# A change to a kernel

A Trainium2 kernel in Tile. Each change is traced through the code before it is run; then its result is given, and at the end why.

## The inputs

From the reference program:

~~~python
D_MODEL = 1024
BATCH = 1
SEQ = 256
DEPTH = 1
GRID_W = 64
CTX_LEN = 256
MLA_HEADS = 8
MLA_NOPE = 64
MLA_ROPE = 32
MLA_QK = MLA_NOPE + MLA_ROPE
MLA_V = 64
Q_LORA = 384
KV_LORA = 256
NA_HEADS = 8
NA_DIM = 64
NA_WIN_H = 8
NA_WIN_W = 16
MIX_WIDTH = MLA_HEADS * MLA_V + NA_HEADS * NA_DIM
Q_COLS = Q_LORA + NA_HEADS * NA_DIM
KV_COLS = KV_LORA + MLA_ROPE + 2 * NA_HEADS * NA_DIM
N_GROUPS = 4
EXPERTS_PER_GROUP = 4
N_EXPERTS = N_GROUPS * EXPERTS_PER_GROUP
TOP_K_IN_GROUP = 2
D_EXPERT = 512
Q_BLOCK = 128
ROPE_THETA = 10000.0
NORM_EPS = 1e-6
MASK_VALUE = -1e30
CHUNK = 64
MEM_LEN = 256
CONV_DIM = D_MODEL
CONV_WIDTH = 3
SB_HEADS = 16
SB_HEAD_DIM = 64
SB_DIM = SB_HEADS * SB_HEAD_DIM
SB_BLOCK = 128
X_HEADS = 4
X_HEAD_DIM = 256
X_DIM = X_HEADS * X_HEAD_DIM
N_BRANCH = 3
D_FF = 4 * D_MODEL
EPS = 1e-6
IN_SPLITS = [CONV_DIM, CONV_DIM, CONV_DIM, SB_DIM, SB_DIM, SB_DIM, X_DIM, N_BRANCH * D_MODEL]
IN_COLS = int(sum(IN_SPLITS))
_drawn_inputs = setup_inputs
def setup_inputs(seed=0):
    out = dict(first_inputs(seed))
    for name, value in second_inputs(seed + 1).items():
        if name != "x":
            out[name + "_2"] = value
    return out
def setup_inputs(seed=0):
    import zlib
    import numpy as np
    out = dict(_drawn_inputs(seed))
    spreads = {}
    factors = {'norm_attn_g': 8.0,
     'norm_ffn_g': 4.568,
     'q_a_norm_g': 8.0,
     'kv_a_norm_g': 8.0,
     'na_rel_bias': 4.199,
     'b_router_group': 7.813,
     'b_router_expert': 8.0,
     'g_mix_2': 2.999,
     'g_mem_2': 8.0,
     'q_norm_g_2': 8.0,
     'k_norm_g_2': 8.0,
     'g_mlp_2': 13.015}
    for name, (base, spread) in spreads.items():
        noise = np.random.default_rng([zlib.crc32(name.encode()), seed]).standard_normal(out[name].shape)
        drawn = base * np.exp(spread * noise) if base else spread * noise
        out[name] = __import__('jax').numpy.asarray(drawn.astype(out[name].dtype))
    for name, factor in factors.items():
        out[name] = (out[name] * factor).astype(out[name].dtype)
    return out
~~~

## The kernel

This version passes the check below. Parts that the changes do not touch are left out, as marked.

~~~python
from collections import deque
from contextlib import ExitStack
import numpy as np
import concourse.bass as bass
import concourse.tile as tile
from concourse import mybir
F32 = mybir.dt.float32
F32R = mybir.dt.float32r
BF = mybir.dt.bfloat16
I32 = mybir.dt.int32
AF = mybir.ActivationFunctionType
OP = mybir.AluOpType
AX = mybir.AxisListType
# ... lines 14 to 27 left out
C_ID, C_U, C_COS, C_SIN, C_NAM, C_IOTA, C_LT = 0, 128, 256, 288, 320, 384, 448
NC_ = 464
def host_consts():
# ... lines 31 to 35 left out
    for t in range(2):
        pos = p + 128 * t
# ... lines 38 to 48 left out
def prep(inp):
    f = {k: np.asarray(v) for k, v in inp.items()}
    a = {}
    a["consts"] = host_consts()
    a["pk"] = np.zeros((128, 128), np.float32)
    a["pk"][:NPK] = np.concatenate([f[n].reshape(r, 128) for n, r in _PK])
    f4 = f["norm_ffn_g"].reshape(2, 128, 4).transpose(0, 2, 1)
    a["pk"][PKC["norm_ffn_g"][0]:PKC["norm_ffn_g"][0] + 8] = f4.reshape(8, 128)
    rb = f["na_rel_bias"][0]
    pad = np.zeros((8, 15, 128), rb.dtype)
    pad[:, :, 48:79] = rb[:, :, ::-1]
    a["relpad"] = pad
    a["wr"] = np.ascontiguousarray(np.concatenate([f["w_router_group"][0], f["w_router_expert"][0]], axis=1))
    a["br"] = np.ascontiguousarray(np.concatenate([f["b_router_group"], f["b_router_expert"]], axis=1))
    a["bmod"] = np.ascontiguousarray(f["b_mod"].reshape(12, 512)[[0, 6, 4, 1, 7, 5, 2, 8, 10, 3, 9, 11]].reshape(4, 3, 512))
    a["fng"] = np.ascontiguousarray(f["final_norm_g"].reshape(1, 1024))
    a["x"], a["ctx"], a["mem"] = f["x"][0], f["ctx"][0], f["mem_2"][0]
    for n in ["w_mod", "w_in", "w_uq", "w_ukv", "w_out", "w_gate", "w_up", "w_down", "w_in_2", "w_conv_out_2",
              "w_sb_out_2", "w_mem_kv_2", "w_x_out_2", "w_out_2", "w_up_2", "w_down_2"]:
        a[n] = f[n][0]
    return {k: np.ascontiguousarray(v) for k, v in a.items()}
class Job:
    def __init__(self, pieces, n, lhs=None, evac=None, acc=None, start=True, stop=True, rhs=None, width=256):
        self.pieces, self.n, self.lhs, self.evac, self.acc = pieces, n, lhs, evac, acc
        self.start, self.stop, self.rhs, self.width = start, stop, rhs, width
def body(tc, d, out, dbg=None, stop=None):
    nc = tc.nc
    V, A, G, T = nc.vector, nc.scalar, nc.gpsimd, nc.tensor
    es = ExitStack()
    cp = es.enter_context(tc.tile_pool(name="cst", bufs=1))
    sp = es.enter_context(tc.tile_pool(name="slots", bufs=1))
    pp = es.enter_context(tc.tile_pool(name="ps", bufs=4, space=bass.MemoryType.PSUM))
    dp = es.enter_context(tc.tile_pool(name="dram", bufs=1, space=bass.MemoryType.DRAM))
# ... lines 82 to 85 left out
    def take(shape, dt=F32, name="t"):
        assert free, ("no slot for", name, [o[1].name if hasattr(o[1], "name") else o[2] for o in owner.values()])
        i = free.popleft()
        uid[0] += 1
        t = sp.tile(shape, dt, name=f"{name}_{uid[0]}", tag=f"s{i}")
        owner[id(t)] = (i, t, name)
        return t
    def give(*ts):
        for t in ts:
            free.append(owner.pop(id(t))[0])
    def bank(tag="b"):
        uid[0] += 1
        return pp.tile([128, 512], F32, name=f"{tag}_{uid[0]}", tag=tag)
# ... lines 99 to 101 left out
    def pump():
        while plan and len(loaded) < lim[0] and len(free) > lim[1]:
            load_next()
    def keep(n):
        lim[:] = [99, n]
        pump()
    def load_next():
        key, shape, src = plan.popleft()
        t = take(shape, F32, "raw")
        loaded[key] = t
# ... lines 112 to 115 left out
    def raw(key):
        while key not in loaded:
            assert plan, key
            load_next()
        return loaded[key]
    def raw_done(key):
        give(loaded.pop(key))
# ... lines 123 to 128 left out
    def plan_w(key, w, K, c0, n, r0=0):
# ... lines 130 to 132 left out
        while k < nk:
            m = min(4, nk - k)
            kk = (key, k)
            plan.append((kk, [128, m, n], kpn(w[r0 + k * 128:r0 + (k + m) * 128, c0:c0 + n])))
            ps.append((kk, m))
            k += m
        return ps
    la = [2]
    flip = [0]
    class Stream:
        def __init__(self):
            self.g = []
            self.prepared = {}
            self.pos = 0
            self.nprep = 0
            self.hold = None
        def add(self, job):
            k = 0
            tot = sum(m for _, m in job.pieces)
            for key, m in job.pieces:
                a = 0
                while a < m:
                    kg = min(2, m - a)
                    self.g.append((job, key, a, k, kg, k == 0, k + kg == tot, a + kg == m))
                    a += kg
                    k += kg
            job.end = len(self.g)
        def prep(self, i):
            job, key, a, k, kg, first, last, done = self.g[i]
            r = raw(key)
            s = take([128, 2, kg, job.n], F32R, "split")
            src = r[:, a:a + kg, :]
            flip[0] += 1
            if flip[0] % 4 == 0:
                V.tensor_copy(s[:, 0], src)
            else:
                A.activation(s[:, 0], src, AF.Copy)
            V.tensor_tensor(s[:, 1], src, s[:, 0].bitcast(F32), op=OP.subtract)
            if done:
                raw_done(key)
                pump()
            self.prepared[i] = s
        def step(self):
            i = self.pos
            end = len(self.g) if self.hold is None else self.hold
            while self.nprep <= min(i + la[0], end - 1):
                self.prep(self.nprep)
                self.nprep += 1
            job, key, a, k, kg, first, last, done = self.g[i]
            s = self.prepared.pop(i)
            if job.rhs is not None:
                self.step_w(job, s, k, kg, first, last)
                give(s)
                pump()
                self.pos += 1
                return
            if first:
                job.accs = job.acc() if job.acc else [bank("acc")[:, :job.n] for _ in job.lhs]
            for m, (hi, lo) in enumerate(job.lhs):
                for kk in range(kg):
                    for j, (x, w) in enumerate(((hi, 0), (lo, 0), (hi, 1))):
                        T.matmul(job.accs[m], x(k + kk), s[:, w, kk, :],
                                 start=job.start and first and kk == 0 and j == 0,
                                 stop=job.stop and last and kk == kg - 1 and j == 2)
                if last and job.evac:
                    job.evac(m, job.accs[m])
# ... lines 199 to 204 stand in the diff
            if first:
                job.accs = job.acc() if job.acc else [bank("acc") for _ in range(nb // per)]
            for b in range(nb):
                bk = job.accs[b // per]
                for hi, lo in job.rhs:
                    o = wd * (b % per)
                    for kk in range(kg):
                        for j, (x, w) in enumerate(((hi, 0), (lo, 0), (hi, 1))):
                            T.matmul(bk[:, o:o + wd], s[:, w, kk, 128 * b:128 * b + 128], x(k + kk),
                                     start=first and b % per == 0 and kk == 0 and j == 0,
                                     stop=last and kk == kg - 1 and j == 2, skip_group_check=True)
                if last and (b + 1) % per == 0:
                    job.evac(b // per, bk)
        def ahead(self, n):
            while self.nprep < min(self.pos + n, len(self.g)):
                self.prep(self.nprep)
                self.nprep += 1
        def run(self, job=None):
            end = job.end if job else len(self.g)
            while self.pos < end:
                self.step()
        def gen(self, job=None):
            end = job.end if job else len(self.g)
            while self.pos < end:
                self.step()
                yield
    S = Stream()
    def lhs_of(hi, lo, toks):
        return [((lambda k, t=t: hi[:, k, t:t + 128]), (lambda k, t=t: lo[:, k, t:t + 128])) for t in toks]
    def interleave(main, *others):
        acc = [0.0] * len(others)
        live = [True] * len(others)
        for _ in main:
            for i, (g, r) in enumerate(others):
                acc[i] += r
                while live[i] and acc[i] >= 1:
                    acc[i] -= 1
                    live[i] = next(g, StopIteration) is not StopIteration
        for i, (g, r) in enumerate(others):
            if live[i]:
                for _ in g:
                    pass
    def interleave_n(main, side, r):
        acc = 0.0
        for _ in main:
            acc += r
            while acc >= 1:
                acc -= 1
                next(side)
    def pipeline(n, stages, lags):
        mx = max(lags)
        for t in range(n + mx):
# ... lines 257 to 259 left out
            yield
    ndbg = [0]
    def dump(name, ap):
        if dbg is not None and name in dbg:
            nc.sync.dma_start(dbg[name], ap)
    cst = cp.tile([128, NC_], F32, name="cst")
    pkr = cp.tile([128, 128], F32, name="pkr")
# ... lines 267 to 269 left out
    nc.sync.dma_start(cst, d["consts"])
    nc.sync.dma_start(pkr, d["pk"])
    ident = cst[:, C_ID:C_ID + 128]
    Um = cst[:, C_U:C_U + 128]
    A.preload_act_table_set("natural_log_exp_and_others")
    br = cp.tile([128, 20], F32, name="br")
    wr = cp.tile([128, 8, 20], F32, name="wr")
# ... lines 277 to 285 left out
    def ld_x(t):
        nc.sync.dma_start(t, d["x"].rearrange("(t p) d -> p t d", p=128))
        nc.sync.dma_start(br, bass.AP(tensor=d["br"].tensor, offset=d["br"].offset, ap=[[0, 128], [1, 20]]))
# ... lines 289 to 293 left out
    def ld_bm(t):
        G.memset(t, 0.0)
# ... lines 296 to 320 left out
    def ld_bias(hh):
        def f(t):
            for r in range(2):
                for h in range(4):
# ... lines 325 to 327 left out
                    G.dma_start(t[64 * r:64 * r + 64, h], src)
# ... lines 329 to 362 left out
    xnd = dp.tile([128, 2, 1024], F32, name="xnd")
# ... lines 364 to 383 left out
    pump()
    ones = cp.tile([128, 128], F32, name="ones")
    V.memset(ones, 1.0)
    junk = [cp.tile([128, 1024], BF, name="junkA", tag="junk")]
    cols = cp.tile([128, NPK], F32, name="cols")
    b = bank()
    T.transpose(b[:, 0:128], pkr, ident)
    V.tensor_copy(cols, b[:, 0:NPK])
    def col(name, i=0, n=None):
        o, r = PKC[name]
        n = r - i if n is None else n
        return cols[:, o + i:o + i + n]
    negL = cp.tile([128, 128], F32R, name="negL")
    V.tensor_scalar(negL, Um, -1.0, None, op0=OP.add)
    onesr = cp.tile([128, 128], F32R, name="onesr")
    V.tensor_scalar(onesr, Um, 0.0, 1.0, op0=OP.mult, op1=OP.add)
    negO = cp.tile([128, 128], F32R, name="negO")
    V.tensor_scalar(negO, Um, 0.0, -1.0, op0=OP.mult, op1=OP.add)
    identb = cp.tile([128, 128], BF, name="identb")
    V.tensor_copy(identb, ident)
    Umb = cp.tile([128, 128], BF, name="Umb")
    V.tensor_copy(Umb, Um)
    onesb = cp.tile([128, 128], BF, name="onesb")
    V.memset(onesb, 1.0)
    maskb = cp.tile([128, 128], BF, name="maskb")
    V.tensor_scalar(maskb, negL.bitcast(F32), 1e30, None, op0=OP.mult)
    def smal(shape, name, dt=F32, bufs=1):
# ... lines 411 to 419 stand in the diff
            for i, c in enumerate(bias):
                h = slice(n // 2 * i, n // 2 * i + n // 2)
                V.tensor_scalar(v[:, h], ss[:, h], 1.0 / D, c, op0=OP.mult, op1=OP.add)
        A.activation(t, v, AF.Ln)
        A.activation(r, t, AF.Exp, scale=-0.5)
        if between:
            between()
        V.tensor_tensor(t, r, r, op=OP.mult)
        V.tensor_tensor(t, t, v, op=OP.mult)
        V.tensor_scalar(t, t, -0.5, 1.5, op0=OP.mult, op1=OP.add)
        V.tensor_tensor(r, r, t, op=OP.mult)
        return r
    def sumsq(acc, src):
        A.activation(junk[0][:, :src.shape[-1]], src, AF.Square, accum_out=acc)
    def trans_bank(srcs, tag="b"):
        bk = bank(tag)
        for i, s in enumerate(srcs):
            p, m = s.shape[0], s.shape[1]
            T.transpose(bk[0:m, i * 128:i * 128 + p], s, ident)
        return bk
    def transposed_pairs(src, nk):
        for kp in range(nk // 2):
            bk = trans_bank([src(tt, 2 * kp + kk) for kk in range(2) for tt in range(2)])
            yield 2 * kp, bk.rearrange("p (k t) -> p k t", k=2)
    def hilo(hi, lo, src, gain=None):
        if gain is None:
            A.activation(hi, src, AF.Copy)
            V.tensor_tensor(lo, src, hi.bitcast(F32), op=OP.subtract)
        else:
            A.activation(hi, src, AF.Copy if isinstance(gain, float) else AF.Identity, scale=gain)
            V.scalar_tensor_tensor(lo, src, gain, hi.bitcast(F32), op0=OP.mult, op1=OP.subtract)
    ssm = smal([128, 2], "ssm")
    def mem_T(src, hi, lo):
        for k0 in range(0, 8, 4):
            bks = [bank(), bank()]
            for kk in (0, 2):
                for k in (kk, kk + 1):
                    for tt in range(2):
                        o = 256 * (k // 2) + 128 * tt
                        T.transpose(bks[k % 2][:, o:o + 128], src[:, tt, (k0 + k) * 128:(k0 + k + 1) * 128], ident)
                for k in (kk, kk + 1):
                    bk = bks[k % 2][:, 256 * (k // 2):256 * (k // 2) + 256]
                    hilo(hi[:, k0 + k], lo[:, k0 + k], bk, col("g_mem_2", k0 + k, 1))
                yield
    memTh, memTl = take([128, 8, 256], F32R, "memTh"), take([128, 8, 256], F32R, "memTl")
    rmem = smal([128, 2], "rmem")
    ktmp = take([128, 2, 1024], F32, "ktmp")
    mkT = take([128, 8, 256], F32, "mkT")
    ssk = [smal([128, 2, 2], f"ssk{c}") for c in range(2)]
    def ev_memk(c):
        def f(m, ps):
            A.activation(ktmp[:, m, 512 * c:512 * c + 512], ps, AF.Identity, scale=rmem[:, m:m + 1])
# ... lines 472 to 474 left out
            if m == 1:
                r = rstd_of(ssk[c].rearrange("p a b -> p (a b)"), 256, f"rk{c}")
# ... lines 477 to 482 left out
    def memk_T(c):
        for k0, bk in transposed_pairs(lambda tt, k: ktmp[:, tt, 512 * c + k * 128:512 * c + k * 128 + 128], 4):
            for kk in range(2):
                A.activation(mkT[:, 4 * c + k0 + kk], bk[:, kk], AF.Identity, scale=col("k_norm_g_2", kk, 1))
    mlhs = lhs_of(memTh, memTl, (0, 128))
    mvt = {0: take([128, 2, 512], F32, "mvt")}
    def ev_memv(c):
        def f(m, ps):
            A.activation(mvt[c][:, m, :], ps, AF.Identity, scale=rmem[:, m:m + 1])
# ... lines 492 to 496 left out
    S.hold = len(S.g)
    la[0] = 1
    for i, _ in enumerate(mem_T(mem, memTh, memTl)):
        if i == 0:
            S.ahead(1)
        else:
            S.step()
    la[0] = 2
    for tt in range(2):
        sumsq(ssm[:, tt:tt + 1], mem[:, tt, :])
    give(mem)
    V.tensor_copy(rmem, rstd_of(ssm, 1024, "rmem0"))
    S.step()
    e16 = smal([128, 16], "e16")
    cc = cols[:, 0:16]
    A.activation(e16, cc, AF.Exp, scale=-1.0)
    V.tensor_scalar(e16, e16, 1.0, None, op0=OP.add)
    V.reciprocal(e16, e16)
    V.tensor_tensor(e16, e16, cc, op=OP.mult)
# ... lines 516 to 564 left out
    for tt in range(2):
# ... lines 566 to 568 left out
    la[0] = 1
    S.step()
    la[0] = 0
    for _ in mr:
# ... lines 573 to 583 left out
    la[0] = 1
# ... lines 585 to 591 left out
    def mod_T():
        for kp in range(4):
            for r, nm, src in ((1, "c", ctxt), (0, "x", xn)):
# ... lines 595 to 601 left out
                hi, lo = [h_of(w, 2 * kp, 256 if nm == "x" else 0, 256, 2) for w in range(2)]
# ... lines 603 to 659 left out
    J_wo = []
    rt = cp.tile([128, 4, 64], F32, name="rt", tag="rt")
    def rope(x1, x2, h, V=V):
# ... lines 663 to 665 left out
        for tt in range(2):
# ... lines 667 to 674 left out
    S.hold = J_nv.end
    for i, _ in enumerate(mod_T()):
# ... lines 677 to 681 left out
    la[0] = 2
# ... lines 683 to 703 left out
    bias = [raw("bias0"), raw("bias1")]
# ... lines 705 to 709 left out
    S.hold = J_ukv[1].end
# ... lines 711 to 720 left out
    a2 = smal([128, 8], "a2")
# ... lines 722 to 726 left out
    def router_const():
        b = bank("acc")
        for k in range(8):
            T.matmul(b[:, 0:20], sh2[:, k:k + 1].to_broadcast([128, 128]), wr[:, k, :], start=(k == 0), stop=(k == 7),
                     skip_group_check=True)
        V.tensor_tensor(br, br, b[:, 0:20], op=OP.add)
# ... lines 733 to 771 left out
    oTh = take([128, 8, 256], F32R, "oTh")
    oTl = take([128, 8, 256], F32R, "oTl")
# ... lines 774 to 778 left out
    def at_s0(i):
        p, j, tt = units[i]
        if p >= 4:
            if j:
                return
            abk[i], abk[i + 1] = bank(), bank()
            for jj in range(2):
                r = slice(64 * jj, 64 * jj + 64)
                T.matmul(abk[i + jj], nqT[r, p - 4, tt * 128:(tt + 1) * 128], nkT[r, p - 4, :], start=True, stop=True)
        else:
            b = abk[i] = bank("acc" if j else "b")
            T.matmul(b, st["qT"][0:96, 2 * p + j, tt * 128:(tt + 1) * 128], kT[p // 2][0:96, (2 * p + j) % 4, :],
                     start=True, stop=True)
    def at_s1(i):
        p, j, tt = units[i]
        b = abk[i]
        if p >= 4:
            bt = bias[(p - 4) // 2][:, 2 * (p % 2) + j, 2 - 2 * tt:6 - 2 * tt, ::-1]
            lv = b[:, 256:512].rearrange("p (e n) -> p e n", e=4)
            V.tensor_tensor(lv, lv, bt, op=OP.add)
        s = sm[:, i % 4]
        V.tensor_reduce(s[:, 0:1], b, AX.X, OP.max, negate=True)
        A.activation(P4[:, i % 4], b, AF.Exp, bias=s[:, 0:1], accum_out=s[:, 1:2])
# ... lines 802 to 807 left out
        p, j, tt = units[i]
# ... lines 809 to 811 left out
    def at_s3(i):
        p, j, tt = units[i]
        if j == 0 or tt == 0:
            return
        b = bank("acc")
        for m in range(4):
            for jj in range(2):
                vv = st["nv"][:, m, (2 * (p - 4) + jj) * 64:(2 * (p - 4) + jj) * 64 + 64] if p >= 4 else \
                    st["v"][:, m, (2 * p + jj) * 64:(2 * p + jj) * 64 + 64]
                T.matmul(b[64 * jj:64 * jj + 64, 0:256], vv, PT[p % 2][:, jj, m, :],
                         start=(m == 0), stop=(m == 3), skip_group_check=True)
        hilo(oTh[:, p], oTl[:, p], b[:, 0:256])
        if p == 7:
            give(nqT, nkT, st["nv"])
# ... lines 826 to 828 left out
            pump()
    gb = {}
    bcb = {}
    def bcast_mm(i, g):
        p = 32 * (2 * i + g)
        acc = bcb[i, g] = bank("b" if i else "acc")
        T.matmul(acc, ones[p:p + 1, :], grow[p:p + 1, :], start=True, stop=True)
    def bcast_rows(i, t):
        for g in range(2):
            bcast_mm(i, g)
            A.activation(t[:, g], bcb[i, g], AF.Copy)
    ss2 = smal([128, 2, 2], "ss2")
    def ev_wo(c):
        def f(m, ps):
            s = slice(512 * c, 512 * c + 512)
            V.tensor_tensor(gb[0][:, 2 + m], ps, gb[0][:, c], op=OP.mult)
            V.tensor_tensor(x[:, m, s], x[:, m, s], gb[0][:, 2 + m], op=OP.add)
            sumsq(ss2[:, m, c:c + 1], x[:, m, s])
        return f
    wol = [((lambda k, t=t: oTh[:, (k + 4) % 8, t:t + 128]), (lambda k, t=t: oTl[:, (k + 4) % 8, t:t + 128]))
           for t in (0, 128)]
    J_wo = [Job(P_wo[c], 512, wol, ev_wo(c)) for c in range(2)]
    for j in J_wo:
        S.add(j)
    side = latents()
    n = 0
    for i, _ in enumerate(pipeline(32, [at_s0, at_s1, at_s1b, at_s2, at_s3], [0, 0, 1, 3, 5])):
        if i < 15:
            while n < 1.6 * (i + 1) and side:
                n += 1
                if next(side, StopIteration) is StopIteration:
                    side = None
        elif side:
            for _ in side:
                pass
            side = None
            lim[:] = [99, 3]
        if i == 31:
            S.hold = len(S.g)
            S.ahead(2)
        if i in (33, 34):
            S.step()
    dump("oTh", oTh.bitcast(F32))
    give(st["qT"], *kT, st["v"], P4, *PT)
    lim[:] = [99, 5]
    gb[0] = take([128, 4, 512], F32, "gb")
    bcast_rows(0, gb[0])
    S.hold = len(S.g)
    S.run(J_wo[0])
    S.step()
    xaT = take([128, 8, 256], F32, "xaT")
    def xa_T(c):
        bks = [bank() for _ in range(2)]
        for tt in range(2):
            for k in range(4):
                o = 256 * (k % 2) + 128 * tt
                T.transpose(bks[k // 2][:, o:o + 128], x[:, tt, 512 * c + k:512 * c + 512:4], ident)
        return bks
    def xa_evac(c, bks):
        for k in range(4):
            bk = bks[k // 2][:, 256 * (k % 2):256 * (k % 2) + 256]
            if k < 2:
                V.tensor_scalar(xaT[:, 4 * c + k], bk, a2[:, 4 * c + k:4 * c + k + 1], None, op0=OP.mult)
            else:
                A.activation(xaT[:, 4 * c + k], bk, AF.Identity, scale=a2[:, 4 * c + k:4 * c + k + 1])
    lgb = bank("acc")
    def logits(c, *tts):
        for tt in tts:
            for k in range(4 * c, 4 * c + 4):
                T.matmul(lgb[:, 20 * tt:20 * tt + 20], xaT[:, k, tt * 128:(tt + 1) * 128], wr[:, k, :],
                         start=(k == 0 and tt == 0), stop=(k == 7), skip_group_check=True)
    G.dma_start(xnd[:, :, 0:512], x[:, :, 0:512])
    xa_evac(0, xa_T(0))
    S.step()
# ... lines 903 to 908 stand in the diff
    def add_x(k, first=False):
        if first:
            yT[k] = bank("acc")
# ... lines 912 to 982 stand in the diff
        D[n] = cp.tile([128, 2, 4, 64], F32R, name=f"D{n}", tag="junk")
        V.tensor_tensor(D[n], iot.to_broadcast([128, 2, 4, 64]), posm[:, :, 4 * n:4 * n + 4, None].to_broadcast([128, 2, 4, 64]),
                        op=OP.is_equal)
    slots_of(0)
    x_lo(xh, xlo, 0, 1)
    t16 = smal([128, 2, 16], "t16")
    ge_ = smal([128, 2, 4], "ge")
    c1 = [smal([128, 2], f"c1_{i}") for i in range(4)]
    V.tensor_scalar(t16, selm, -1.0, -NEG, op0=OP.add, op1=OP.mult)
    V.tensor_reduce(c1[0], lg[:, :, 0:4], AX.X, OP.max)
    V.tensor_tensor(t16, t16, lg[:, :, 4:20], op=OP.add)
    V.tensor_tensor(ge_, lg[:, :, 0:4], c1[0][:, :, None].to_broadcast([128, 2, 4]), op=OP.subtract)
    V.tensor_reduce(c1[1], t16, AX.X, OP.max)
    V.tensor_tensor(t16, t16, c1[1][:, :, None].to_broadcast([128, 2, 16]), op=OP.subtract)
    A.activation(ge_, ge_, AF.Exp)
    A.activation(t16, t16, AF.Exp)
    A.preload_act_table_set("silu_and_others")
    xg = {}
    xh_ = {0: (xh, xlo)}
    def gather(n):
        xh, xlo = xh_[n]
        Dn = [D[n][:, tt].rearrange("p e c -> p (e c)") for tt in range(2)]
        def part(q, bks, i):
            h, tt = (xh, xh, xlo, xlo)[i], i % 2
            for k in range(4):
                T.matmul(bks[k // 2][:, 256 * (k % 2):256 * (k % 2) + 256],
                         h[:, tt, (4 * q + k) * 128:(4 * q + k + 1) * 128], Dn[tt],
                         start=(i == 0 and k % 2 == 0), stop=(i == 3), skip_group_check=True)
        def evac(q, bks):
            for k in range(4 * q, 4 * q + 4):
                bk = bks[(k % 4) // 2][:, 256 * (k % 2):256 * (k % 2) + 256]
                if k in (0, 1, 4, 6):
                    V.tensor_scalar(xg[n][:, k], bk, a2[:, k:k + 1], sh2[:, k:k + 1], op0=OP.mult, op1=OP.add)
                else:
# ... lines 1017 to 1023 stand in the diff
                part(q, bq[q], 3)
                evac(q, bq[q])
            return
        for q in range(2):
            bks = [bank(), bank()]
            for i in range(4):
                part(q, bks, i)
            evac(q, bks)
            yield
    xg[0] = take([128, 8, 256], F32, "xg")
    for _ in gather(0):
        pass
    give(xh, xlo)
    bl = bank()
    T.matmul(bl[:, 0:32], onesb, selc, start=True, stop=True, skip_group_check=True)
    comb = smal([128, 2, 16], "comb")
    V.tensor_reduce(c1[2], ge_, AX.X, OP.add)
    V.tensor_reduce(c1[3], t16, AX.X, OP.add)
    V.tensor_tensor(c1[2], c1[2], c1[3], op=OP.mult)
    V.reciprocal(c1[2], c1[2])
    V.tensor_tensor(comb, t16, c1[2][:, :, None].to_broadcast([128, 2, 16]), op=OP.mult)
    cw3 = smal([128, 2, 16, 3], "cw3", BF)
    crest = smal([128, 2, 16], "crest")
    for i in range(3):
        V.tensor_copy(cw3[:, :, :, i], crest if i else comb)
        if i < 2:
            V.tensor_tensor(crest, crest if i else comb, cw3[:, :, :, i], op=OP.subtract)
    dump("comb", comb)
    fgm = smal([128, 8], "fgm")
    V.tensor_tensor(fgm, col("final_norm_g"), col("g_mix_2"), op=OP.mult)
    cover = smal([128, 2, 16], "cover")
    V.scalar_tensor_tensor(cover, posm, CAP - 1000.0, comb, op0=OP.is_ge, op1=OP.mult)
    tot = smal([128, 16], "tot")
    V.tensor_reduce(tot, bl[:, 0:32].rearrange("p (t e) -> p e t", t=2), AX.X, OP.add)
    V.tensor_reduce(cm, tot, AX.X, OP.max)
    V.tensor_scalar(cm, cm, CAP + 0.5, None, op0=OP.is_gt)
    over = smal([1, 1], "over", I32)
    V.tensor_copy(over, cm[0:1])
    DT = None
    wc = cp.tile([128, 2, 2], F32, name="wc")
    def pair_map():
        return RA[:, 2, 0:192].bitcast(BF).rearrange("p (t e c) -> p t e c", t=2, e=3)
    def map_pair(p):
        Dp = pair_map()
        V.tensor_tensor(Dp[:, :, 0:2], iot.to_broadcast([128, 2, 2, 64]),
                        posm[:, :, 2 * p:2 * p + 2, None].to_broadcast([128, 2, 2, 64]), op=OP.is_equal)
        V.tensor_copy(Dp[:, :, 2], Dp[:, :, 0])
    def slot_weights(p):
        bk = bank()
        Dp = pair_map()
        for s in range(2):
            for tt in range(2):
                T.matmul(bk[:, 6 * s:6 * s + 6], Dp[:, tt, s:s + 2].rearrange("p e c -> p (e c)"),
                         cw3[:, tt, 2 * p:2 * p + 2, :].rearrange("p e i -> p (e i)"),
                         start=(s == 0 and tt == 0), stop=(s == 1 and tt == 1), skip_group_check=True)
        V.tensor_reduce(wc.rearrange("p s e -> p (s e)"), bk[:, 0:12].rearrange("p (s i) -> p s i", i=3), AX.X, OP.add)
    def build_DT(p):
        bk = bank()
        Dp = pair_map()
        for s in range(2):
            for tt in range(2):
                T.matmul(bk[:, (2 * s + tt) * 128:(2 * s + tt + 1) * 128],
                         Dp[:, tt, s:s + 2].rearrange("p e c -> p (e c)"), identb,
                         start=(s == 0 and tt == 0), stop=(s == 1 and tt == 1), skip_group_check=True)
        A.activation(DT, bk, AF.Copy)
    lim[:] = [99, 0]
    pump()
    gu = {}
    def moe_up(e, k0, k1):
        if k0 == 0:
            gu[e] = bank()
        b = gu[e]
        for k in range(k0, k1):
            lt = xg[e // 4][:, k, (e % 4) * 64:(e % 4) * 64 + 64]
            for j, nm in enumerate("ug" if e % 2 else "gu"):
                T.matmul(b[64 * j:64 * j + 64, :], lt, raw((nm, e, k // 4))[:, k % 4, :],
                         start=(k == 0), stop=(k == 7), skip_group_check=True)
            if k % 4 == 3:
                for nm in "gu":
                    raw_done((nm, e, k // 4))
                pump()
    def pair_tiles(p):
        return (gm[:, 2, :], gm[:, 3, :]) if p else (RA[:, 1, :], RA[:, 0, :])
    def moe_act(e):
        b = gu.pop(e)
        sl, hd = pair_tiles(e // 2)
        lo, hi = (slice(64, 128), slice(0, 64)) if e % 2 else (slice(0, 64), slice(64, 128))
        A.activation(sl[lo], b[lo, :], AF.Silu)
        V.tensor_tensor(hd[hi], b[hi, :], sl[lo], op=OP.mult)
    def hT_pair():
        return RA[:, 3, :].rearrange("p (k c) -> p k c", k=4)
    def moe_hT(p):
        hd = pair_tiles(p)[1]
        bk = bank()
        for k in range(4):
            T.transpose(bk[:, 128 * k:128 * k + 128], hd[:, 256 * (k // 2) + k % 2:256 * (k // 2) + 256:2], ident)
        V.tensor_copy(RA[:, 3, :], bk)
    def moe_down(e, evac=True):
        b = bank()
        t = hT_pair()[:, :, 0:64] if e % 2 else hT_pair()[:, :, 64:128]
        for k in range(4):
            for j in range(2):
                dh = j ^ (e % 2)
                T.matmul(b[64 * j:64 * j + 64, :], t[:, k, :], raw(("d", e, k // 2))[:, k % 2, 512 * dh:512 * dh + 512],
                         start=(k == 0), stop=(k == 3), skip_group_check=True)
            if k % 2:
                raw_done(("d", e, k // 2))
        pump()
        if evac:
            moe_out(e, b)
        return b
    def moe_out(e, b):
# ... lines 1136 to 1138 left out
        for r, dh in pd:
            V.scalar_tensor_tensor(RA[r, dh, :], b[r, :], wc[r, dh, e % 2:e % 2 + 1], gm[r, dh], op0=OP.mult, op1=OP.mult)
# ... lines 1141 to 1143 left out
    def moe_comb(p):
        for dh in range(2):
            for w in range(2):
                for i in range(4):
                    k = 4 * dh + i
                    T.matmul(y_of(k), RB[:, w, dh, 128 * i:128 * i + 128], DT[:, 256 * dh:256 * dh + 256],
                             start=False, stop=(p == 7 and w == 1), skip_group_check=True)
# ... lines 1151 to 1154 left out
    def ev_sqk(i, c):
        def f(b, ps):
            V.tensor_tensor(s2["qk"[i]][:, 4 * c + 2 * b:4 * c + 2 * b + 2], ps.rearrange("p (a t) -> p a t", a=2),
                            s2["rb"][:, i:i + 1, :].to_broadcast([128, 2, 256]), op=OP.mult)
        return f
    def ev_sv(c):
        def f(m, ps):
            A.activation(svt[:, m, 512 * c:512 * c + 512], ps, AF.Identity, scale=r12[:, m:m + 1])
        return f
    def ev_xq(c):
        def f(m, ps):
            A.activation(xqs[:, m, 512 * c:512 * c + 512], ps, AF.Identity, scale=r12[:, m:m + 1])
# ... lines 1167 to 1169 left out
    def ev_ch(c):
        def f(b, ps):
            V.tensor_tensor(s2["u"][:, 2 * b:2 * b + 2], ps.rearrange("p (a t) -> p a t", a=2),
                            s2["rb"][:, 2:3, :].to_broadcast([128, 2, 256]), op=OP.mult)
# ... lines 1174 to 1186 left out
    def conv(k):
# ... lines 1188 to 1190 left out
        A.activation(y, u, AF.Identity, scale=wj[2])
        V.scalar_tensor_tensor(y[:, 1:256], u[:, 0:255], wj[1], y[:, 1:256], op0=OP.mult, op1=OP.add)
        V.scalar_tensor_tensor(y[:, 2:256], u[:, 0:254], wj[0], y[:, 2:256], op0=OP.mult, op1=OP.add)
    gates = [None] * 3
    def ev_g(i, c):
        def f(m, ps):
            A.activation(gates[i][:, m, 512 * c:512 * c + 512], ps, AF.Sigmoid, scale=r12[:, m:m + 1])
        return f
    J2 = {}
    for nm, c in O_in2:
        if nm in ("sq", "sk"):
            J2[nm, c] = Job(P_in2[nm, c], 512, evac=ev_sqk(nm == "sk", c), rhs=urhs,
                            acc=(lambda: [bank(), bank()]) if (nm, c) == ("sq", 0) else None)
        elif nm in ("ch", "cc", "cb"):
            J2[nm, c] = Job(P_in2[nm, c], 512, evac={"ch": ev_ch, "cc": ev_cc, "cb": ev_cb}[nm](c), rhs=urhs)
        else:
            J2[nm, c] = Job(P_in2[nm, c], 512, ulhs, ev_g(int(nm[1]), c) if nm[0] == "g" else {"sv": ev_sv, "xq": ev_xq}[nm](c))
        S.add(J2[nm, c])
    i = S.pos
    S.g[i:i + 8] = [S.g[i + j] for j in (0, 1, 2, 4, 5, 3, 6, 7)]
    S.hold = S.pos
    def beyond():
        flag = nc.values_load(over[0:1, 0:1], min_val=0, max_val=1)
        with tc.If(flag > 0, label="over"):
            hbb = take([128, 2048], F32, "hb")
            hb = hbb[:, 0:1024].rearrange("p (t n) -> p t n", t=2)
            hbT = hbb[:, 1024:2048].rearrange("p (k t) -> p k t", k=4)
# ... lines 1218 to 1224 stand in the diff
                    k = k0 + kk
                    V.tensor_scalar(h2T[:, k], bk[:, kk], a2[:, k:k + 1], sh2[:, k:k + 1], op0=OP.mult, op1=OP.add)
            give(xb)
            for e in range(NE):
                wt = {}
                for nm, w in (("g", d["w_gate"]), ("u", d["w_up"])):
                    for kh in range(2):
                        wt[nm, kh] = take([128, 4, 512], F32, "fb")
                        G.dma_start(flat(wt[nm, kh]), runs(w[e][512 * kh:512 * kh + 512, :], 4))
                for tt in range(2):
                    bg, bu = bank(), bank()
                    for nm, b in (("g", bg), ("u", bu)):
                        for k in range(8):
                            T.matmul(b, h2T[:, k, tt * 128:(tt + 1) * 128], wt[nm, k // 4][:, k % 4, :],
                                     start=(k == 0), stop=(k == 7))
                    A.activation(hb[:, tt], bg, AF.Silu)
                    V.scalar_tensor_tensor(hb[:, tt], bu, cover[:, tt, e:e + 1], hb[:, tt], op0=OP.mult, op1=OP.mult)
                for t in wt.values():
                    give(t)
                wd = [take([128, 4, 512], F32, "fb") for _ in range(2)]
                for dh in range(2):
                    G.dma_start(wd[dh], kpn(d["w_down"][e][:, 512 * dh:512 * dh + 512]))
                    G.tensor_tensor(wd[dh], wd[dh], gm[:, dh:dh + 1].to_broadcast([128, 4, 512]), op=OP.mult)
                for k0, bk in transposed_pairs(lambda tt, k: hb[:, tt, k * 128:(k + 1) * 128], 4):
                    A.activation(hbT[:, k0:k0 + 2], bk, AF.Copy)
                for dh in range(2):
                    for i in range(4):
                        for k in range(4):
                            T.matmul(y_of(4 * dh + i), wd[dh][:, k, 128 * i:128 * i + 128], hbT[:, k, :], start=False,
                                     stop=False, skip_group_check=True)
                give(*wd)
            give(hbb, h2T)
        A.preload_act_table_set("silu_and_others")
    for e in range(NE):
# ... lines 1259 to 1269 left out
        if e % 2 == 0:
            if e and e % 4 == 0:
                g = gather(e // 4)
                next(g)
                moe_hT(p - 1)
                next(g)
                give(*xh_[e // 4])
                pump()
# ... lines 1278 to 1281 left out
            else:
# ... lines 1283 to 1286 left out
                else:
                    RA = take([128, 4, 512], F32, "RA")
                    lim[:] = [99, 0]
                    pump()
# ... lines 1291 to 1294 left out
        else:
            moe_up(e, 0, 4)
            if e == 1:
                RB = take([128, 2, 2, 512], F32R, "RB")
                lim[:] = [99, 0]
                pump()
                DT = cp.tile([128, 512], F32R, name="DT", tag="DT")
# ... lines 1302 to 1305 left out
            if e % 4 == 3 and e < 12:
                x_lo(*hl, 0)
                x_hi(hl[0], 1)
# ... lines 1309 to 1314 left out
        if e % 4 == 3:
            give(xg.pop(e // 4))
            if e < 12:
                xg[e // 4 + 1] = take([128, 8, 256], F32, "xg")
            pump()
# ... lines 1320 to 1327 left out
        if e == 12:
            junk[0] = cp.tile([128, 1024], BF, name="junkB", tag="junk")
# ... lines 1330 to 1338 left out
    S.hold = None
# ... lines 1340 to 1364 left out
        for tt in range(2):
# ... lines 1366 to 1370 left out
    la[0] = 2
# ... lines 1372 to 1382 left out
    for tt in range(2):
# ... lines 1384 to 1392 left out
    rb = s2["rb"] = take([128, 3, 256], F32, "rb")
# ... lines 1394 to 1398 left out
    for tt in range(2):
# ... lines 1400 to 1545 left out
    S.hold = None
# ... lines 1547 to 1607 left out
    def ev_up(j):
        def f(i, ps):
# ... lines 1610 to 1613 left out
            hi, lo = [hidT[j][:, w, 2 * i:2 * i + 2, :].rearrange("p a t -> p (a t)") for w in range(2)]
# ... lines 1615 to 1650 left out
    for tt in range(2):
# ... lines 1652 to 1654 left out
    V.tensor_tensor(r5[0], r5_, r5_, op=OP.mult)
# ... lines 1656 to 1679 left out
~~~

## The check

Each version is built for the chip and then run in the instruction-level simulator with its race detector on. The run must end, and the outputs must be finite and agree with the reference within bounds. A version can fail by a data race, a semaphore race, a deadlock, NaN or inf, wrong values, a read of memory that it has not written, or a refusal by the build. The simulator fills memory that was never written with NaN and refuses most reads of bytes that still belong to an earlier tile. Tile gives a tile its slot at its first write; tiles of one tag take their slots in the order in which the code first writes them, while other ready work may be reordered; a deadlock over slots is found when the kernel is built. The race detector takes semaphore waits and drains, with what follows from them, as order. Queue order serves between TensorE's matmuls and transposes, except in the row-tile case below; on another engine it does not order a compute instruction's write after an earlier compute instruction's read, whatever the distance. It also counts as data races, when nothing orders them, two engines on one PSUM bank and 32-partition quadrant, reads included; two matmuls from different row tiles of one tiling mode into one bank and quadrant; and two Pool instructions in which different Q7 cores both read or both write the same 16 partitions, the cores being counted from each operand's start partition. A wait on an engine's compute instruction covers its earlier compute instructions. Most reads of SBUF or PSUM bytes last written under another tensor's name are refused, padding included.

## Change 1, to the kernel above

~~~diff
--- before.py
+++ after.py
@@ -199,6 +199,27 @@
             give(s)
             pump()
             self.pos += 1
+        def by_tile(self, job):
+            i0 = self.pos
+            while self.nprep < job.end:
+                self.prep(self.nprep)
+                self.nprep += 1
+            job.accs = [bank("acc")[:, :job.n] for _ in job.lhs]
+            for m, (hi, lo) in enumerate(job.lhs):
+                for i in range(i0, job.end):
+                    _, key, a, k, kg, first, last, done = self.g[i]
+                    s = self.prepared[i]
+                    for kk in range(kg):
+                        for j, (x, w) in enumerate(((hi, 0), (lo, 0), (hi, 1))):
+                            T.matmul(job.accs[m], x(k + kk), s[:, w, kk, :], start=first and kk == 0 and j == 0,
+                                     stop=last and kk == kg - 1 and j == 2)
+                    if last:
+                        job.evac(m, job.accs[m])
+                    yield m, i - i0
+            for i in range(i0, job.end):
+                give(self.prepared.pop(i))
+            self.pos = job.end
+            pump()
         def step_w(self, job, s, k, kg, first, last):
             nb, wd = job.n // 128, job.width
             per = 512 // wd
@@ -411,9 +432,10 @@
         return cp.tile(shape, dt, name=name, tag=name, bufs=bufs)
     def rstd_of(ss, D, name, bias=None, between=None):
         n = ss.shape[-1]
-        v = smal([128, n], name + "_v")
+        tmp = name if bias is not None or between is None else "rb"
+        v = smal([128, n], tmp + "_v")
         r = smal([128, n], name + "_r")
-        t = smal([128, n], name + "_t")
+        t = smal([128, n], tmp + "_t")
         if bias is None:
             V.tensor_scalar(v, ss, 1.0 / D, EPS, op0=OP.mult, op1=OP.add)
         else:
@@ -903,6 +925,7 @@
     keep(2)
     logits(0, 0, 1)
     lim[:] = [99, 5]
+    router_const()
     yT = [None] * 4
     def y_of(k):
         return yT[k % 4][:, 256 * (k // 4):256 * (k // 4) + 256]
@@ -912,71 +935,92 @@
         for tt in range(2):
             T.matmul(y_of(k)[:, tt * 128:(tt + 1) * 128], x[:, tt, k * 128:(k + 1) * 128], ident,
                      start=first and tt == 0, stop=False, skip_group_check=True)
-    la[0] = 4
-    S.run(J_wo[1])
-    la[0] = 2
-    router_const()
-    give(oTh, oTl, gb[0])
-    dump("x2", x)
-    G.dma_start(xnd[:, :, 512:1024], x[:, :, 512:1024])
-    keep(4)
-    xb = xa_T(1)
-    ss2t = smal([128, 2], "ss2t")
-    V.tensor_tensor(ss2t, ss2[:, :, 0], ss2[:, :, 1], op=OP.add)
-    r2 = rstd_of(ss2t, 1024, "r2", between=lambda: xa_evac(1, xb))
-    add_x(0, True)
-    add_x(1, True)
-    logits(1, 0, 1)
-    give(xaT)
-    keep(4)
-    gm = take([128, 4, 512], F32, "gm")
-    xh = take([128, 2, 1024], F32R, "xh")
-    xlo = take([128, 2, 1024], F32R, "xlo")
-    keep(1)
     def fo(t):
         return t.rearrange("p (h j q) -> p h j q", h=2, j=4)
     def fi(t):
         return t.rearrange("p (h q j) -> p h j q", h=2, j=4)
+    r2 = [None, None]
     def x_hi(hi, *tts):
         for tt in tts:
-            A.activation(fo(hi[:, tt]), fi(x[:, tt, :]), AF.Identity, scale=r2[:, tt:tt + 1])
+            A.activation(fo(hi[:, tt]), fi(x[:, tt, :]), AF.Identity, scale=r2[tt])
     def x_lo(hi, lo, *tts):
         for tt in tts:
             for h in range(2):
-                V.scalar_tensor_tensor(fo(lo[:, tt])[:, h], fi(x[:, tt, :])[:, h], r2[:, tt:tt + 1],
+                V.scalar_tensor_tensor(fo(lo[:, tt])[:, h], fi(x[:, tt, :])[:, h], r2[tt],
                                        fo(hi[:, tt].bitcast(F32))[:, h], op0=OP.mult, op1=OP.subtract)
-    x_hi(xh, 0)
     lg = smal([128, 2, 20], "lg")
-    for tt in range(2):
-        V.scalar_tensor_tensor(lg[:, tt], lgb[:, 20 * tt:20 * tt + 20], r2[:, tt:tt + 1], br, op0=OP.mult, op1=OP.add)
-    dump("lg", lg)
-    add_x(2, True)
-    add_x(3, True)
-    bcast_rows(1, gm)
-    x_hi(xh, 1)
     rank = smal([128, 2, 5, 4], "rank")
-    lq = lg.rearrange("p t (g e) -> p (t g) e", g=5)
-    others, own = lq[:, :, None, :].to_broadcast([128, 10, 4, 4]), lq[:, :, :, None].to_broadcast([128, 10, 4, 4])
-    cmp = cp.tile([128, 320], F32, name="cmp", tag="junk")
-    gt, ge = [cmp[:, 160 * i:160 * i + 160].rearrange("p (g i j) -> p g i j", g=10, i=4) for i in range(2)]
-    V.tensor_tensor(ge, others, own, op=OP.is_ge)
-    V.tensor_tensor(gt, others, own, op=OP.is_gt)
-    V.tensor_tensor(ge, ge, cst[:, C_LT:C_LT + 16].rearrange("p (i j) -> p i j", i=4)[:, None].to_broadcast([128, 10, 4, 4]),
-                    op=OP.mult)
-    V.tensor_tensor(gt, gt, ge, op=OP.max)
-    V.tensor_reduce(rank.rearrange("p t g e -> p (t g) e"), gt, AX.X, OP.add)
     goh = smal([128, 2, 4], "goh")
     selm = smal([128, 2, 16], "selm", BF)
-    V.tensor_scalar(goh, rank[:, :, 0], 0.0, None, op0=OP.is_equal)
-    V.scalar_tensor_tensor(selm.rearrange("p t (g e) -> p t g e", g=4), rank[:, :, 1:5], 1.5,
-                           goh[:, :, :, None].to_broadcast([128, 2, 4, 4]), op0=OP.is_lt, op1=OP.mult)
-    bl = bank()
     selc = selm.rearrange("p t e -> p (t e)")
-    T.matmul(bl[:, 0:32], Umb, selc, start=True, stop=False, skip_group_check=True)
-    T.matmul(bl[:, 16:32], onesb, selm[:, 0], start=False, stop=True, skip_group_check=True)
     posm = smal([128, 2, 16], "posm")
     cm = smal([128, 1], "cm")
-    V.scalar_tensor_tensor(posm, selm, -1000.0, bl[:, 0:32].rearrange("p (t e) -> p t e", t=2), op0=OP.mult, op1=OP.add)
+    cmp = rt.rearrange("p a b -> p (a b)")
+    def root(tt):
+        bks = [bank() for _ in range(2)]
+        for k in range(4):
+            T.transpose(bks[k // 2][:, 128 * (k % 2):128 * (k % 2) + 128], x[:, tt, 512 + k:1024:4], ident)
+        t = smal([128, 1], "ss2t")
+        V.tensor_tensor(t, ss2[:, tt, 0:1], ss2[:, tt, 1:2], op=OP.add)
+        def evac():
+            for k in range(4):
+                o, i = xaT[:, 4 + k, tt * 128:(tt + 1) * 128], bks[k // 2][:, 128 * (k % 2):128 * (k % 2) + 128]
+                if k < 2:
+                    V.tensor_scalar(o, i, a2[:, 4 + k:5 + k], None, op0=OP.mult)
+                else:
+                    A.activation(o, i, AF.Identity, scale=a2[:, 4 + k:5 + k])
+        r2[tt] = rstd_of(t, 1024, f"r2{tt}", between=evac)
+    def select(tt):
+        V.scalar_tensor_tensor(lg[:, tt], lgb[:, 20 * tt:20 * tt + 20], r2[tt], br, op0=OP.mult, op1=OP.add)
+        lq = lg[:, tt].rearrange("p (g e) -> p g e", g=5)
+        others, own = lq[:, :, None, :].to_broadcast([128, 5, 4, 4]), lq[:, :, :, None].to_broadcast([128, 5, 4, 4])
+        gt, ge = [cmp[:, 80 * i:80 * i + 80].rearrange("p (g i j) -> p g i j", g=5, i=4)
+                  for i in range(2)]
+        V.tensor_tensor(ge, others, own, op=OP.is_ge)
+        V.tensor_tensor(gt, others, own, op=OP.is_gt)
+        V.tensor_tensor(ge, ge, cst[:, C_LT:C_LT + 16].rearrange("p (i j) -> p i j", i=4)[:, None].to_broadcast([128, 5, 4, 4]),
+                        op=OP.mult)
+        V.tensor_tensor(gt, gt, ge, op=OP.max)
+        V.tensor_reduce(rank[:, tt], gt, AX.X, OP.add)
+        V.tensor_scalar(goh[:, tt], rank[:, tt, 0], 0.0, None, op0=OP.is_equal)
+        V.scalar_tensor_tensor(selm[:, tt].rearrange("p (g e) -> p g e", g=4), rank[:, tt, 1:5], 1.5,
+                               goh[:, tt, :, None].to_broadcast([128, 4, 4]), op0=OP.is_lt, op1=OP.mult)
+    def position(tt):
+        bl = bank()
+        T.matmul(bl[:, 0:16], Umb, selm[:, tt], start=True, stop=(tt == 0), skip_group_check=True)
+        if tt:
+            T.matmul(bl[:, 0:16], onesb, selm[:, 0], start=False, stop=True, skip_group_check=True)
+        V.scalar_tensor_tensor(posm[:, tt], selm[:, tt], -1000.0, bl[:, 0:16], op0=OP.mult, op1=OP.add)
+    for m, i in S.by_tile(J_wo[1]):
+        if (m, i) == (1, 0):
+            root(0)
+        if (m, i) == (1, 1):
+            logits(1, 0)
+        if (m, i) == (1, 2):
+            select(0)
+            position(0)
+    la[0] = 2
+    give(oTh, oTl, gb[0])
+    dump("x2", x)
+    G.dma_start(xnd[:, :, 512:1024], x[:, :, 512:1024])
+    keep(3)
+    add_x(0, True)
+    root(1)
+    xh = take([128, 2, 1024], F32R, "xh")
+    xlo = take([128, 2, 1024], F32R, "xlo")
+    x_hi(xh, 0)
+    add_x(1, True)
+    logits(1, 1)
+    give(xaT)
+    gm = take([128, 4, 512], F32, "gm")
+    keep(1)
+    select(1)
+    x_hi(xh, 1)
+    add_x(2, True)
+    bcast_rows(1, gm)
+    dump("lg", lg)
+    position(1)
+    add_x(3, True)
     iot = cst[:, C_IOTA:C_IOTA + 64][:, None, None, :]
     D = {}
     def slots_of(n):
@@ -1017,7 +1061,7 @@
                     A.activation(xg[n][:, k], bk, AF.Identity, scale=a2[:, k:k + 1], bias=sh2[:, k:k + 1])
         if n == 0:
             bq = [[bank(), bank()] for _ in range(2)]
-            for i in range(3):
+            for i in (0, 1, 2):
                 for q in range(2):
                     part(q, bq[q], i)
             for q in range(2):
@@ -1218,7 +1262,7 @@
             xb = take([128, 2, 1024], F32, "xb")
             G.dma_start(xb, xnd)
             for tt in range(2):
-                V.tensor_scalar(xb[:, tt], xb[:, tt], r2[:, tt:tt + 1], None, op0=OP.mult)
+                V.tensor_scalar(xb[:, tt], xb[:, tt], r2[tt], None, op0=OP.mult)
             h2T = take([128, 8, 256], F32, "h2b")
             for k0, bk in transposed_pairs(lambda tt, k: xb[:, tt, 512 * (k // 4) + k % 4:512 * (k // 4) + 512:4], 8):
                 for kk in range(2):
~~~

### Trace

1. The hunks, in order.
 - `by_tile` is a new Stream generator. It takes two "acc" banks, runs token tile by token tile over the remaining groups, and yields `(m, i - i0)`.
 - `rstd_of` shares its `_v` and `_t` temporaries under "rb_v" and "rb_t" when it has neither `bias` nor `between`.
 - `router_const()` moves to before the end of `J_wo[1]` (one "acc" bank, `br`).
 - The large hunk splits statistics, logits, selection and position by token tile. `r2` becomes two [128,1] tiles, `cmp` moves onto `rt`, and `gm`, `xh`, `xlo` are taken in another order.
 - The gather loop becomes `(0, 1, 2)`.
 - The overflow branch reads `r2[tt]`.

2. `by_tile` begins with `i0 = self.pos`, so the value of `pos` at its call is needed. The calls before it lie in unchanged code. They are `S.run(J_wo[0])`, then `S.step()`, then the taking of `xaT` and `lgb`, the `xnd` DMA, `xa_evac(0, xa_T(0))`, and a second `S.step()`. The hunk that starts at `keep(2)` comes right after that second step and removes neither one.
 - `run` ends with `pos = J_wo[0].end`.
 - The jobs are added back to back by `for j in J_wo: S.add(j)`, so nothing sits between them.
 - The first `S.step()` is therefore group 0 of `J_wo[1]`, and the second is group 1.

3. How many groups has `J_wo[1]`? `oTh` is [128,8,256], and `wol` walks `(k + 4) % 8`, so there are 8 k-tiles. `add` cuts each piece by `kg = min(2, m - a)`, and `plan_w` makes pieces of `min(4, nk - k)`. With pieces of 4 this gives k = 0, 2, 4, 6, which is four groups. The line that builds `P_wo` is left out. Whatever its pieces, only group 0 has `first`, because it is set by `k == 0`.

4. What did the two steps do? In `step`, group 0 has `first`, so `job.accs` becomes two "acc" banks and the first matmul on each has `start=True`. Group 1 adds to them. After these, k-tiles 0 to 3 are in those two banks, and `prepared` no longer holds either group. The old code continued with `S.run(J_wo[1])`, where `first` is false and `job.accs` is kept.

5. Does `by_tile` continue with the same banks? It runs `job.accs = [bank("acc")[:, :job.n] for _ in job.lhs]` with no test. The two partial sums are left behind, and the generator's matmuls go to new tiles. Their flag is `start=first and kk == 0 and j == 0`.
 - First trip: m=0, i=i0 (k=4, group 2), `first` false, so start is False.
 - Next: m=0, i=i0+1 (k=6), start is False, and stop is True on its last product.
 - m=1: the same, with start False throughout.
 
 No matmul of either tile opens its group. The Trainium skill's PSUM page says that a matmul without the first flag adds wherever the bit is set from an earlier matmul and overwrites only where it is clear. The "acc" tag has four slots, reused since the attention units and `J_wo[0]`, and matmuls have set bits over their columns. The first access of a new accumulator thus adds to bytes that belong to an earlier tile. This is a read of another tile's data. Even if the bits were clear, half of the contraction would be missing from `x`.

6. Which yields reach the caller? With four groups, i0 is group 2, so `i - i0` takes 0 and 1. `(1, 0)` calls `root(0)`, `(1, 1)` calls `logits(1, 0)`, and `(1, 2)` never occurs. `select(0)` and `position(0)` are then never called. These are the only writers of `lg[:, 0]`, `rank[:, 0]`, `selm[:, 0]` and `posm[:, 0]`. Later `position(1)` multiplies `onesb` by `selm[:, 0]`, and `slots_of(0)` reads `posm` for both tiles. Both are reads of memory never written. This second finding rests on pieces of 4; step 5 does not.

7. Is `root(0)` at `(1, 0)` reading a finished `x[:, 0]`? `job.evac(0, ...)` runs at the last group of m=0, before any m=1 yield, and it writes `x[:, 0, 512:]` and `ss2[:, 0, 1:2]`. The order is closed by that evac.

8. "acc" slots: `lgb` is live, and the old accumulators have had their last access at the second step. `router_const` takes one bank and finishes with the add into `br`. The new pair makes three live banks of four. Later come `yT[0]`, `yT[1]`, then `select(1)` as the last reader of `lgb`, then `yT[2]` and `yT[3]`. `bcast_mm(1, g)` uses tag "b". At most four are live, so no slot cycle shows here.

9. `br` moved earlier: `router_const` reads `sh2` and `wr` and adds to `br` once. `select` reads `br` afterwards, in program order. Good.

10. `cmp` on `rt`: [128,4,64] gives 256 columns, and `80 * i + 80` ends at 160. Both halves are written before they are read. The two `select` calls share the bytes, and Tile orders that. `r2[tt]` is a [128,1] fp32 scalar, legal for both engines. The names "r20_r" and "r21_r" keep the two apart.

11. `rstd_of` sharing: the `_v` and `_t` of calls without `between` share a tag at `bufs=1`, and each is read only inside its own call, so the sequence of first writes follows the code. Widths differ, and a tag takes the largest. The change to `(0, 1, 2)` matches `range(3)`.

12. Weighing: steps 2 to 5 hold on every schedule, since Python fixes `pos` when the kernel is traced. The earliest fault in execution is the unopened accumulation into freshly named "acc" banks over an earlier tile's bytes. The unwritten `selm` and `posm` halves follow in the same class. A refusal at build over the unopened group or the unwritten tile part is possible, and wrong values would follow if neither were caught. The forecast is a failure by reading stale or unwritten memory.

Verdict before the run: it reads memory that it has not written, or goes out of bounds (chance of passing: 4 in 100).

### Result

The version read memory that it had not written, or went out of bounds.

~~~text
RuntimeError: Attempt to read data for psum tensor acc_312_2371 (id: 158) accessed memory that's potentially conflicting with
  - acc_301_2295 (line 98, 
~~~

## Trying a fix

Step 5 of the trace found this fault. `acc_312` is likely the first bank `by_tile` names, and `acc_301` a bank of the two earlier steps; both come from `bank`, line 98, where the message is cut. Removing both steps makes `by_tile` own all groups and cures step 6.

~~~diff
--- before.py
+++ after.py
@@ -898,5 +898,4 @@
     S.hold = len(S.g)
     S.run(J_wo[0])
-    S.step()
     xaT = take([128, 8, 256], F32, "xaT")
     def xa_T(c):
@@ -922,5 +921,4 @@
     G.dma_start(xnd[:, :, 0:512], x[:, :, 0:512])
     xa_evac(0, xa_T(0))
-    S.step()
     keep(2)
     logits(0, 0, 1)
~~~

`by_tile` now starts at group 0, so each bank opens with start=True and receives all eight k-tiles. With likely four groups, yield (1, 2) exists and `select(0)` and `position(0)` run. After `keep(2)` two slots should remain free, exactly what the two outstanding splits need. That tight count, and the selection of tile 0 that never ran before, are the remaining risks. Chance of passing: 85 in 100.

The patched version passed the check.

The pass confirms that `by_tile` works when it starts at group 0 of `J_wo[1]`; the patched version was not run on a chip. The patch cures the fault and keeps the change. It gives up the two groups of products placed before and between the first transposes of `x` and the first logits. That yield `(1, 2)` exists, and that two slots suffice, rested on left-out lines. Neither removal was tested alone.

## Why change 1 failed

The rule comes from the code and the Trainium skill's PSUM page: a matmul without the first flag adds wherever the bits are set, and in this code only group 0 sets that flag. A driver that takes over midway has to keep the banks already in use, or open its new banks itself and add the earlier sums; otherwise it has to start at the group where `first` is true. A chip would be harmed at least by what step 6 found, with four groups: `select(0)` and `position(0)` are never called. Before the change, `S.run(J_wo[1])` kept `job.accs`.

The trace in hindsight. Steps 2 to 5 decided it, from the code. Step 1, "when it has neither `bias` nor `between`", is false: `name if bias is not None or between is None else "rb"` shares only when `bias` is None and `between` is given. Step 11, "calls without `between` share a tag", repeats it, and its "Widths differ" is wrong for the printed sharers: both `root` calls pass [128,1].

Step 6 and the "half" in step 5 rested on the unseen `P_wo`, as pieces of 4. The patched version starts `by_tile` at group 0, so with four groups `(1, 2)` occurs, and its pass agrees with that. The result settles the doubt in step 12 about a build refusal: the version was built, and the read was refused when it ran.

To carry over. When a step-wise job is handed to a new driver midway, list the groups already run, then check that the accumulator is kept or its sums are added later, that each new accumulator is opened by a start flag or starts from zeros, and that the yielded indices reach every case the caller tests.
